# A change to a kernel

A Trainium2 kernel in raw Bass. Each change is traced through the code before it is run; then its result is given, and at the end why.

## The inputs

From the reference program:

~~~python
D_MODEL = 1024
BATCH = 1
SEQ = 512
DEPTH = 2
DEC_BATCH = 8
DEC_SEQ = 1
PAST_LEN = 2048
PAGE_SIZE = 128
N_A = DEPTH // 2
N_B = DEPTH - N_A
PLE_DIM = 256
EPS = 1e-6
GLA_HEADS = 4
GLA_DK = D_MODEL // 2
GLA_DV = D_MODEL
GLA_HK = GLA_DK // GLA_HEADS
GLA_HV = GLA_DV // GLA_HEADS
GATE_RANK = 16
GATE_NORM = 16.0
CHUNK = 64
GLA_IN = 2 * GLA_DK + 2 * GLA_DV + GATE_RANK
SB_HEADS = 16
SB_HD = D_MODEL // SB_HEADS
SB_WIDTH = SB_HEADS * SB_HD
Q_BLOCK = 128
SB_BIAS_INIT = -8.0
kernel_name = 'yoco_gla_stickbreaking_step'
_drawn_inputs = setup_inputs
def setup_inputs(seed: int = 0) -> dict:
    key = jax.random.key(seed)
    ks = jax.random.split(key, 24)
    n_pages = PAST_LEN // PAGE_SIZE
    n_pool = (DEC_BATCH * n_pages * 5) // 4
    def nrm(k, shape, scale=1.0):
        return jax.random.normal(k, shape, jnp.float32) * scale
    perm = jax.random.permutation(ks[5], n_pool)[:DEC_BATCH * n_pages]
    page_table = perm.reshape(DEC_BATCH, n_pages).astype(jnp.int32)
    return {
        'x_prompt': nrm(ks[0], (BATCH, SEQ, D_MODEL)),
        'x_sample': nrm(ks[1], (DEC_BATCH, DEC_SEQ, D_MODEL)),
        'state_gla': nrm(ks[2], (N_A, DEC_BATCH, GLA_HEADS, GLA_HK, GLA_HV), 0.3),
        'cache_k': nrm(ks[3], (n_pool, PAGE_SIZE, SB_HEADS, SB_HD)),
        'cache_v': nrm(ks[4], (n_pool, PAGE_SIZE, SB_HEADS, SB_HD)),
        'page_table': page_table,
        'p_prompt': nrm(ks[6], (DEPTH, BATCH, SEQ, PLE_DIM)),
        'p_sample': nrm(ks[7], (DEPTH, DEC_BATCH, DEC_SEQ, PLE_DIM)),
        'g_pre': 1.0 + nrm(ks[8], (DEPTH, D_MODEL), 0.05),
        'w_ple_gate': nrm(ks[9], (DEPTH, D_MODEL, D_MODEL), D_MODEL ** -0.5),
        'w_ple_up': nrm(ks[10], (DEPTH, PLE_DIM, D_MODEL), 0.5 * PLE_DIM ** -0.5),
        'g_ple': 1.0 + nrm(ks[11], (DEPTH, D_MODEL), 0.05),
        'gla_w_in': nrm(ks[12], (N_A, D_MODEL, GLA_IN), D_MODEL ** -0.5),
        'gla_w_gk2': nrm(ks[13], (N_A, GATE_RANK, GLA_DK), GATE_RANK ** -0.5),
        'gla_b_gk': nrm(ks[14], (N_A, GLA_DK), 0.1),
        'gla_g_out': 1.0 + nrm(ks[15], (N_A, GLA_HV), 0.05),
        'gla_w_out': nrm(ks[16], (N_A, GLA_DV, D_MODEL), 0.5 * GLA_DV ** -0.5),
        'g_kv': 1.0 + nrm(ks[17], (D_MODEL,), 0.05),
        'w_kv': nrm(ks[18], (D_MODEL, 2 * SB_WIDTH), D_MODEL ** -0.5),
        'sb_w_in': nrm(ks[19], (N_B, D_MODEL, 2 * SB_WIDTH), D_MODEL ** -0.5),
        'sb_bias': SB_BIAS_INIT + nrm(ks[22], (N_B, SB_HEADS), 0.3),
        'sb_w_out': nrm(ks[20], (N_B, SB_WIDTH, D_MODEL), 0.5 * SB_WIDTH ** -0.5),
        'g_final': 1.0 + nrm(ks[21], (D_MODEL,), 0.05),
    }
def setup_inputs(seed=0):
    import zlib
    import numpy as np
    out = dict(_drawn_inputs(seed))
    spreads = {}
    factors = {'cache_k': 8.0,
     'cache_v': 7.744,
     'g_ple': 8.0,
     'gla_g_out': 4.168,
     'sb_w_in': 8.0,
     'sb_bias': 8.0,
     'sb_w_out': 7.562}
    for name, (base, spread) in spreads.items():
        noise = np.random.default_rng([zlib.crc32(name.encode()), seed]).standard_normal(out[name].shape)
        drawn = base * np.exp(spread * noise) if base else spread * noise
        out[name] = __import__('jax').numpy.asarray(drawn.astype(out[name].dtype))
    for name, factor in factors.items():
        out[name] = (out[name] * factor).astype(out[name].dtype)
    return out
~~~

## The kernel

This version passes the check below. Parts that the changes do not touch are left out, as marked.

~~~python
import concourse.bass as bass
from concourse import mybir
from contextlib import ExitStack
F32 = mybir.dt.float32
F32R = mybir.dt.float32r
BF16 = mybir.dt.bfloat16
I32 = mybir.dt.int32
ALU = mybir.AluOpType
ACT = mybir.ActivationFunctionType
AX = mybir.AxisListType
P = 128
D = 1024
KT = D // P
NP_TOK = 512
NS = 8
T = NP_TOK + NS
H2 = T // 2
TB = NP_TOK // P
PLE = 256
EPS = 1e-6
GH, HK, HV = 4, 128, 256
# ... lines 22 to 25 left out
SH, HD = 16, 64
NPG = 16
# ... lines 28 to 30 left out
SW = 32
# ... lines 32 to 34 left out
for _name, _n, _per in (("gk", 2, 1), ("q", 4, 1), ("k", 4, 1), ("v", 8, 1), ("g", 8, 1),
                        ("wo0", 8, 1), ("ple0", 8, 1), ("q1", 8, 1), ("g1", 8, 1), ("K", 8, 1), ("V", 8, 1),
                        ("wo1", 8, 1), ("ple1", 8, 1)):
    PHASES[_name] = (_j, _n, _m)
    _j += _n
    _m += 1 if _name == "gk" else _n * _per
NJOBS = _j
# ... lines 42 to 48 stand in the diff
S_BLOCKS = [(name, k) for name, n in S_STAGES for k in range(n)]
S_FIRST = {name: sum(n for _, n in S_STAGES[:i]) for i, (name, _) in enumerate(S_STAGES)}
S_DONE = {name: S_FIRST[name] + n for name, n in S_STAGES}
S_BANK = {"qk": 2, "v": 6, "g": 2, "wo": 5, "up": 6, "ple": 7, "q1": 5}
S_WIDE = S_FIRST["q1"]
NSB = len(S_BLOCKS)
# ... lines 55 to 66 left out
SLOT_OF = [i % 8 if i < S_WIDE else (i - S_WIDE) % 4 for i in range(NSB)]
# ... lines 68 to 73 left out
for _e, _s in enumerate(SLOT_OF):
# ... lines 75 to 77 left out
QUAD = 4
PAIR_BUF, PAIR_TURN = {}, {}
for _p in range(1, NJOBS // 2):
    _first = PHASES[UNSPLIT[0]][0] // 2
    _native = _first <= _p < PHASES["K"][0] // 2
    PAIR_BUF[_p] = (1, 0, 2, 3)[(_p - _first) % 4] if _native else _p % 2
    PAIR_TURN[_p] = sum(b == PAIR_BUF[_p] for b in PAIR_BUF.values())
# ... lines 85 to 97 stand in the diff
    for name, (j0, n, m0) in PHASES.items():
        if j0 <= job < j0 + n:
            return name
    raise ValueError(job)
def tiles_through(job):
    if job < PHASES["q"][0]:
        return 1
    j0, _, m0 = PHASES[phase_of(job)]
# ... lines 106 to 111 left out
    return sum(not unsplit(j) for j in range(job + 1))
# ... lines 113 to 117 left out
    return sum(on_pool(i) for i in range(n))
# ... lines 119 to 122 left out
    return sum(on_act(i) for i in range(n))
# ... lines 124 to 133 left out
class Steps:
    def __init__(self, engine, sem):
        self.engine, self.sem, self.n = engine, sem, 0
    def did(self, ins):
        self.n += 1
        ins.then_inc(self.sem, 1)
    def wait(self):
        self.engine.wait_ge(self.sem, self.n)
    def then(self, ins):
        self.did(ins)
        self.wait()
def build(nc, x_prompt, x_sample, state_gla, cache_k, cache_v, page_table, p_prompt, p_sample,
# ... lines 146 to 148 left out
    with ExitStack() as ctx:
        top = [(nc.sbuf_base + 63) // 64 * 64]
        def at(name, shape, dt, offset):
            return nc.alloc_sbuf_tensor_at(name, shape, dt, offset=offset)
        def size(shape, dt=F32):
            n = 2 if dt == BF16 else 4
            for s in shape[1:]:
                n *= s
            return (n + 63) // 64 * 64
        def new(name, shape, dt=F32):
            t = at(name, shape, dt, top[0])
            top[0] += size(shape, dt)
            assert top[0] <= nc.sbuf_usable_end, (name, top[0] - nc.sbuf_usable_end)
            return t
        hT = new("hT", [P, KT, T])
# ... lines 164 to 171 stand in the diff
        rstd = new("rstd", [P, T])
        ident = new("ident", [P, P])
        ones = new("ones", [P, P])
        identb = new("identb", [P, P], BF16)
        maskneg = new("maskneg", [P, P], BF16)
# ... lines 177 to 179 left out
        hmask, gmask, smask = new("hmask", [P, SH]), new("gmask", [P, 8]), new("smask", [P, 2])
        biasrow = new("biasrow", [1, P])
        biasbc = new("biasbc", [P, SH])
        nbiasbc = new("nbiasbc", [P, SH])
# ... lines 184 to 196 left out
        offA = top[0]
# ... lines 198 to 216 left out
        offB = off_phase
# ... lines 218 to 247 left out
        q1T = new("q1T", [P, KT, NP_TOK])
        K1T = new("K1T", [P, KT, T])
        assert top[0] <= off_phase
        top[0] = offB + 2 * size([P, KT, T])
        g1T = new("g1T", [P, KT, T])
        off_V1 = top[0]
        V1 = new("V1", [P, TB, D])
        assert end_gla <= nc.sbuf_usable_end
        off_slots = nc.sbuf_usable_end // 64 * 64 - 4 * D * 4
        assert off_slots >= off_gla and off_slots + D * 4 >= top[0]
        slot += [at(f"slot{4 + i}", [P, D], F32, off_slots + (1 + i) % 4 * D * 4) for i in range(4)]
        w_lo_k0 = at("w_lo_k0", [P, 1024], F32R, off_work)[:]
# ... lines 260 to 280 stand in the diff
        bank = [pp[i // 2][:, i % 2, :] for i in range(8)]
        sA = {name: bank[b][:, 0:HV] for name, b in S_BANK.items()}
        sB, sC = bank[3], bank[2]
        def chunk_bank(c):
# ... lines 285 to 291 left out
        def S(name):
            if name not in sems:
                sems[name] = ctx.enter_context(nc.semaphore(name))
            return sems[name]
        block = ctx.enter_context(nc.Block())
        def weight_pair_source(p):
            name = phase_of(2 * p)
            o = (2 * p - PHASES[name][0]) * P
            w, c0 = {"q": (gla_w_in[0], 0), "k": (gla_w_in[0], 512), "v": (gla_w_in[0], 1024),
# ... lines 301 to 330 left out
        def last_tile(name):
            j0, n, _ = PHASES[name]
            return tiles_through(j0 + n - 1)
# ... lines 334 to 338 left out
        def _(sp):
# ... lines 340 to 348 left out
            def slot_free(e):
# ... lines 350 to 360 left out
                else:
                    sp.wait_ge(S("v_used"), (before - NSB - NPAGES) // QUAD + 1)
            def load_block(i):
                name, k = S_BLOCKS[i]
                w, c0 = {"qk": (gla_w_in[0], 0), "v": (gla_w_in[0], 1024), "g": (gla_w_in[0], 2048), "wo": (gla_w_out[0], 0),
                         "up": (w_ple_up[0], 0), "ple": (w_ple_gate[0], 0), "q1": (sb_w_in[0], 0)}[name]
                slot_free(i)
                sp.dma_start(slot[SLOT_OF[i]][:], w[k * P:(k + 1) * P, c0:c0 + D]).then_inc(S(f"slot_in{SLOT_OF[i]}"), 16)
# ... lines 369 to 377 left out
            def load_page(n):
# ... lines 379 to 381 left out
                if s == 8 and SLOT_TURN[NSB + n] == 1:
                    sp.wait_ge(S("sq_summed"), 3 * KT)
                    sp.wait_ge(S("mm"), tiles_through(PHASES["K"][0]))
                src = cache_k if n < NPAGES else cache_v
                sp.dma_start(slot[s][:], src[bass.ds(idx, 1)].rearrange("o t h d -> (o t) (h d)")).then_inc(S(f"slot_in{s}"), 16)
            def query_everywhere(b):
# ... lines 388 to 391 left out
                sp.dma_start(qb[:, b % 2, :], q_rows[b:b + 1, :].to_broadcast([P, D])).then_inc(S(f"qb_in{b % 2}"), 16)
            sp.wait_ge(S("ptab_in"), 16)
            for n in range(2 * NPAGES):
# ... lines 395 to 402 left out
                    query_everywhere(n // NPG + 1)
                if n == FEW + 4:
                    sp.wait_ge(S("o_mm"), GH)
# ... lines 406 to 412 stand in the diff
                sp.wait_ge(S("y_done"), b + 1)
                sp.dma_start(y_prompt[0, b * P:(b + 1) * P, :], ystage[:, b, :]).then_inc(S("results"), 16)
            sp.wait_ge(S("y_done"), TB // 2 + 1)
            sp.dma_start(y_sample[:, 0, :], ysrow[:, :]).then_inc(S("results"), 16)
# ... lines 417 to 419 left out
            sp.wait_ge(S("kv_ss"), 16 * 4)
# ... lines 421 to 424 left out
        def _(pool):
            own = Steps(pool, S("pool_steps"))
            own.then(nc.gpsimd.memset(ident[:], 0.0))
            nc.gpsimd.affine_select(out=ident[:], in_=ident[:], compare_op=ALU.not_equal, fill=1.0, base=0,
                                    pattern=[[-1, P]], channel_multiplier=1).then_inc(S("ident"), 1)
# ... lines 430 to 435 left out
            own.wait()
# ... lines 437 to 449 left out
            own.wait()
# ... lines 451 to 457 left out
            def sum_squares(n):
# ... lines 459 to 461 left out
                if n % KT == 0:
                    pool.wait_ge(S("kv_ss"), 64)
# ... lines 464 to 469 left out
            def multiply_pages(job):
                for n in pages_at(job):
                    if on_pool(n):
# ... lines 473 to 475 left out
                        nc.gpsimd.tensor_tensor(slot[s][:], slot[s][:], qb[:, (n // NPG) % 2, :],
                                                ALU.mult).then_inc(S("k_mul_pool"), 1)
            pool.wait_ge(S("s_used"), S_WIDE)
            nc.gpsimd.memset(attT[:], 0.0).then_inc(S("att_zero"), 1)
            for j in range(PHASES["v"][0], PHASES["K"][0]):
# ... lines 481 to 490 stand in the diff
        def _(act):
            own = Steps(act, S("act_steps"))
            def load_pair(p):
# ... lines 494 to 496 left out
                if (unsplit(2 * p) and p >= whole0 + 4) or (p >= 2 and not unsplit(2 * p) and unsplit(2 * p - 4)):
                    act.wait_ge(S("mm"), tiles_through(2 * (p - 4) + 1))
                elif PAIR_BUF[p] >= 2:
                    act.wait_ge(S("mm"), tiles_through(2 * whole0 - 1))
# ... lines 501 to 504 left out
            def split_hi(j):
# ... lines 506 to 512 left out
                if j >= 2:
                    act.wait_ge(S("mm"), tiles_through(PHASES["K"][0] - 3 if unsplit(j - 2) else j - 2))
                if j == 3:
                    act.wait_ge(S("w_split"), 2)
                raw, hi, _ = split_views(j)
                nc.scalar.copy(hi, raw).then_inc(S("w_hi"), 1)
                if j % 2 == 0 and j and j != PHASES["K"][0]:
                    load_pair(p + 1)
            def x_hi(n, src):
                g = x_gain(n)
                dst = x_whole(n) if n // KT in xn else x_parts(n)[0]
                if g is None:
                    nc.scalar.copy(dst, src).then_inc(S("x_hi"), 1)
                else:
                    nc.scalar.activation(dst, src, ACT.Copy, scale=g).then_inc(S("x_hi"), 1)
# ... lines 528 to 635 left out
            def sum_page(job):
                for n in filter(on_act, pages_at(job - 1)):
                    act.wait_ge(S("k_mul_pool"), pool_pages(n + 1))
                    b = n // NPG
                    for h in range(SH):
                        part = slot[SLOT_OF[NSB + n]][:, h * HD:(h + 1) * HD]
                        ins = nc.scalar.activation(part, part, ACT.Copy,
# ... lines 643 to 663 left out
            def o_rms(h):
                own.wait()
                cols = slice(TB * h, TB * h + TB)
# ... lines 667 to 681 left out
                    act.wait_ge(S("mm"), last_tile("g"))
# ... lines 683 to 720 left out
                act.wait_ge(S("evac"), tiles_through(j))
# ... lines 722 to 728 left out
            for u in range(8):
# ... lines 730 to 732 left out
                act.wait_ge(S("evac"), tiles_through(j))
# ... lines 734 to 743 left out
            def kv_tile(t):
# ... lines 745 to 752 left out
                if t % 4 == 0 and t:
                    act.wait_ge(S("kv_ss"), 16 * (t // 4))
                nc.scalar.copy(sqacc[0:NS, (t % 4) * P:(t % 4 + 1) * P], bank[5][0:NS, 0:P]).then_inc(S("kv_out"), 1)
                act.wait_ge(S("kv_out"), t + 1)
# ... lines 757 to 759 left out
                if t % 4 == 3:
                    out = (k_sample if t < 8 else v_sample)[:, 0].rearrange("b h d -> b (h d)")
                    c0 = (u - 3) * P
                    act.dma_start(out[:, c0:c0 + 512], sqacc[0:NS, 0:512]).then_inc(S("kv_ss"), 16)
                if t == 15:
                    act.dma_start(v_prompt[0].rearrange("(b p) h d -> p b (h d)", p=P), V1[:, :, :]).then_inc(S("v_st"), 16)
            def sample_sigmoids(g):
                act.wait_ge(S("z_t"), g + 1)
                c = slice(g * 512, (g + 1) * 512)
                nc.scalar.activation(scum[:, c], bank[SBANKS[g]], ACT.Sigmoid, bias=nbiascol[:], scale=-HD ** -0.5)
                nc.scalar.activation(ssig[:, c], bank[SBANKS[g]], ACT.Sigmoid, bias=biascol[:],
                                     scale=HD ** -0.5).then_inc(S("s1_sig"), 1)
            def sample_weights_out(g):
# ... lines 773 to 797 stand in the diff
                    loads_at(j)
                    sum_page(j)
                    if i == 7:
                        split_hi(j + 1)
                    act.wait_ge(S("evac"), tiles_through(j))
                    if i >= 2:
                        act.wait_ge(S("silu"), i - 1)
                    sigmoid_tile(16 + i, g1T[:, i, :], work[:, 2 + i % 2, :])
                    if i >= 4:
                        x_hi(4 * KT + 2 * i - 8, hT[:, 2 * i - 8, :])
                        x_hi(4 * KT + 2 * i - 7, hT[:, 2 * i - 7, :])
                    if i == 4:
                        for g in range(4):
                            sample_sigmoids(g)
                    if i == 6:
                        for g in range(4):
                            sample_weights_out(g)
# ... lines 815 to 850 stand in the diff
                act.wait_ge(S("evac"), tiles_through(j))
                if u == 0:
                    for c in range(2):
                        embedding(c, 3 + c, pT1, bank[4 + c])
                        nc.scalar.copy(pT1[:, c, NP_TOK:T], bank[6 + c][:, 0:NS]).then_inc(S("p_out"), 1)
                x_hi(6 * KT + u, hT[:, u, :])
                square(3 * KT + u, hT[:, u, :])
            for u in range(8):
# ... lines 859 to 862 left out
                act.wait_ge(S("evac"), tiles_through(j))
# ... lines 864 to 866 left out
                if u:
# ... lines 868 to 870 left out
                    nc.scalar.copy(ysrow[:, k * P:(k + 1) * P], bank[7][0:NS, 0:P]).then_inc(S("y_out"), 1)
# ... lines 872 to 875 left out
            nc.scalar.activation(ytok[0:NS, TB:TB + 1], ysum[0:NS, TB:TB + 1], ACT.Sqrt, bias=epsc[0:NS],
                                 scale=1.0 / D).then_inc(S("y_root"), 1)
            act.wait_ge(S("y_rstd"), 2)
            act.wait_ge(S("y_last"), 1)
            for b in range(TB // 2, TB):
                nc.scalar.activation(ystage[:, b, :], ystage[:, b, :], ACT.Copy,
                                     scale=ytok[:, b:b + 1]).then_inc(S("y_scaled"), 1)
                act.wait_ge(S("y_scaled"), b - TB // 2 + 1)
                act.dma_start(y_prompt[0, b * P:(b + 1) * P, :], ystage[:, b, :]).then_inc(S("results"), 16)
        @block.vector
        def _(dve):
            own = Steps(dve, S("dve_steps"))
            def split_lo(j):
                if j >= NJOBS or unsplit(j):
                    return
                dve.wait_ge(S("w_hi"), splits_through(j))
                raw, hi, lo = split_views(j)
                nc.vector.tensor_tensor(lo, raw, hi.bitcast(F32), ALU.subtract).then_inc(S("w_split"), 1)
            def x_lo(n, src):
                dve.wait_ge(S("x_hi"), n + 1)
                hi, lo = x_parts(n)
                g = x_gain(n)
                if g is None:
                    nc.vector.tensor_tensor(lo, src, hi.bitcast(F32), ALU.subtract).then_inc(S("x_ready"), 1)
                else:
                    nc.vector.scalar_tensor_tensor(lo, src, g, hi.bitcast(F32), ALU.mult,
                                                   ALU.subtract).then_inc(S("x_ready"), 1)
# ... lines 903 to 910 left out
                nc.vector.tensor_tensor(like(dst), src, like(rstd[:]), ALU.mult).then_inc(S("evac"), 1)
# ... lines 912 to 951 left out
            src, _ = product_of(0)
            nc.vector.tensor_tensor(sqacc[0:RANK, 0:NP_TOK], src[0:RANK], rstd[0:RANK, 0:NP_TOK], ALU.mult).then_inc(S("evac"), 1)
# ... lines 954 to 968 left out
                nc.vector.scalar_tensor_tensor(qT[:, h, :], src, HK ** -0.5, like(rstd[:]), ALU.mult, ALU.mult).then_inc(S("evac"), 1)
# ... lines 970 to 1037 left out
            def score_pages(job, part=0, parts=1):
                pages = pages_at(job - 1)
                for n in pages[len(pages) * part // parts:len(pages) * (part + 1) // parts]:
                    if on_act(n):
                        continue
                    at, b = slot[SLOT_OF[NSB + n]][:], n // NPG
# ... lines 1044 to 1065 left out
            def state_steps(h, chunks):
# ... lines 1067 to 1069 left out
                for c in chunks:
# ... lines 1071 to 1073 left out
                    if c == 0:
                        ins = nc.vector.tensor_copy(states[:, 0, :], kv)
                    else:
                        dve.wait_ge(S("st_step"), h * NCH + c)
                        ins = nc.vector.scalar_tensor_tensor(states[:, c, :], states[:, c - 1, :],
# ... lines 1079 to 1092 left out
                nc.vector.tensor_tensor(gT[:, u, :], src, work[:, 2 + u % 2, 0:NP_TOK], ALU.mult).then_inc(S("evac"), 1)
# ... lines 1094 to 1123 left out
                nc.vector.tensor_tensor(like(hT[:, u, :]), src, like(hT[:, u, :]), ALU.add).then_inc(S("evac"), 1)
# ... lines 1125 to 1163 left out
            def sample_gate(b):
                dve.wait_ge(S("sf_mm"), b + 1)
                both = g1T[:, :, NP_TOK + 2 * b:NP_TOK + 2 * b + 2]
                nc.vector.tensor_tensor(both, both, bank[6].rearrange("p (k s n) -> p k s n", k=KT, s=2)[:, :, :, 0],
                                        ALU.mult).then_inc(S("so1_used"), 1)
            for i in range(24):
# ... lines 1170 to 1179 left out
                if i < 8:
# ... lines 1181 to 1187 left out
                    nc.vector.tensor_tensor(g1T[:, u, :], g1T[:, u, :], work[:, 2 + u % 2, :], ALU.mult).then_inc(S("silu"), 1)
# ... lines 1189 to 1196 left out
                if i == 8:
                    own.did(nc.vector.tensor_reduce(hmask[:], ident[:].rearrange("p (g h) -> p h g", h=SH), AX.X, ALU.add))
                    own.then(nc.vector.tensor_reduce(gmask[:], ident[:].rearrange("p (g h) -> p g h", h=SH), AX.X, ALU.add))
                    nc.vector.tensor_reduce(smask[:], gmask[:].rearrange("p (g s) -> p s g", s=2), AX.X,
                                            ALU.add).then_inc(S("masks_s"), 1)
                if i == 4:
                    nc.vector.memset(scum[:, PAST:PAST + 1], 1.0)
                    dve.wait_ge(S("s1_sig"), 4)
                    own.then(nc.vector.tensor_tensor_scan(scum[:, PAST - 1::-1], scum[:, PAST - 1::-1],
                                                          ones[:, 0:1].to_broadcast([P, PAST]), 1.0, ALU.mult, ALU.mult))
                    nc.vector.tensor_tensor(ssig[:], ssig[:], scum[:, 1:PAST + 1], ALU.mult).then_inc(S("a_s"), 1)
            for i in range(2):
# ... lines 1209 to 1255 stand in the diff
                add_residual(j, u)
                x_lo(6 * KT + u, hT[:, u, :])
            for u in range(8):
                j = PHASES["ple1"][0] + u
# ... lines 1260 to 1264 left out
                nc.vector.tensor_scalar(g1T[:, u, :], hT[:, u, :], gcol[:, GFINAL + u:GFINAL + u + 1], None,
                                        ALU.mult).then_inc(S("y_t"), 1)
# ... lines 1267 to 1271 left out
            nc.vector.tensor_copy(ystage[:, :, D - P:D], bank[6].rearrange("p (b n) -> p b n", b=TB)).then_inc(S("y_last"), 1)
            nc.vector.tensor_copy(ysrow[:, D - P:D], bank[7][0:NS, 0:P]).then_inc(S("y_last"), 1)
            dve.wait_ge(S("y_rstd"), 2)
            dve.wait_ge(S("y_last"), 2)
            for b in range(TB // 2):
                nc.vector.tensor_scalar(ystage[:, b, :], ystage[:, b, :], ytok[:, b:b + 1], None,
                                        ALU.mult).then_inc(S("y_done"), 1)
            nc.vector.tensor_scalar(ysrow[:, :], ysrow[:, :], ytok[0:NS, TB:TB + 1], None, ALU.mult).then_inc(S("y_done"), 1)
        @block.tensor
        def _(pe):
            pe.wait_ge(S("consts"), 1)
            pe.wait_ge(S("vec_in"), 96)
            nc.tensor.transpose(bank[7][:, 0:NVEC], vrows[:, :], ident[0:NVEC, 0:NVEC]).then_inc(S("gcol_t"), 1)
# ... lines 1285 to 1292 left out
            def s_rows(name, hs, part=0, parts=1):
                n = dict(S_STAGES)[name]
                out = sA[name]
                for k in range(n * part // parts, n * (part + 1) // parts):
# ... lines 1297 to 1300 left out
                    for g in range(GH):
                        if name == "qk":
                            cols = w[:].rearrange("p (s h n) -> p h s n", s=2, h=GH)[:, g]
                            dst = out[SW * g:SW * (g + 1), :].rearrange("p (s n) -> p s n", s=2)
                        else:
                            cols, dst = w[:, g * HV:(g + 1) * HV], out[SW * g:SW * (g + 1), :]
                        last = nc.tensor.matmul(dst, x, cols, start=(k == 0), stop=(k == n - 1), skip_group_check=True)
                    last.then_inc(S("s_used"), 1)
            def product(j, x0, wait_x=False, tiles=range(KT)):
# ... lines 1310 to 1315 left out
                    pe.wait_ge(S("evac"), tiles_before(j))
# ... lines 1317 to 1332 left out
                _, wh, wl = split_views(j)
# ... lines 1334 to 1629 left out
            def kv_transposes(t):
                pe.wait_ge(S("evac"), PHASES["K"][2] + t + 1)
                if t:
                    pe.wait_ge(S("kv_out"), t)
                token_major(K1T[:, t, :] if t < 8 else work[:, 2 + t % 2, :], S("kv_t"))
            def sample_scores_back(g):
# ... lines 1636 to 1639 left out
                for c in range(4):
                    last = nc.tensor.transpose(bank[SBANKS[g]][:, c * P:(c + 1) * P], zall[:, g * 4 + c, :], ident[:])
                last.then_inc(S("z_t"), 1)
            def sample_weights_back(g):
                if g == 0:
                    pe.wait_ge(S("a_s"), 1)
                for c in range(4):
# ... lines 1647 to 1686 stand in the diff
                    n = (TB - kb) * P
                    for e in range(2):
                        h, r = 2 * i + e, e * HD
                        last = nc.tensor.matmul(bank[5][r:r + HD, kb * P:NP_TOK], V1[:, kb, h * HD:(h + 1) * HD],
                                                pat[e][:, AO[kb]:AO[kb] + n], start=(kb == 0), stop=(kb == TB - 1),
                                                skip_group_check=True)
                last.then_inc(S("o_p"), 1)
            def value_quad(m0):
                b, j0 = m0 // NPG, m0 % NPG
                e0 = NSB + NPAGES + m0
                for e in range(e0, e0 + QUAD):
                    pe.wait_ge(S(f"slot_in{SLOT_OF[e]}"), 16 * SLOT_TURN[e])
                if j0 == 0 and b and b % 2 == 0:
                    pe.wait_ge(S("so1_used"), b // 2)
                for t in range(2):
                    for g in range(QUAD):
                        c = ((j0 + g) * NS // 2 + b // 2) * ZC + b % 2 * SH
                        last = nc.tensor.matmul(pp[3][32 * g:32 * g + 32, t, :], zs[:, c:c + 32],
                                                slot[SLOT_OF[e0 + g]][:, t * 512:(t + 1) * 512],
                                                start=(j0 == 0 and b % 2 == 0), stop=(j0 == NPG - QUAD and b % 2 == 1),
                                                skip_group_check=True)
                last.then_inc(S("v_used"), 1)
# ... lines 1709 to 1716 left out
            for i in range(24):
# ... lines 1718 to 1726 left out
                    pe.wait_ge(S("zs_pad"), 1)
                if i >= 8:
                    if i > 8 and (i - 8) % PER_TWO == 0:
# ... lines 1730 to 1753 stand in the diff
            for c in range(2):
                embedded(pin1, c, 4 + c)
                nc.tensor.transpose(bank[6 + c][:, 0:NS], ps1[:, c * P:(c + 1) * P],
                                    ident[0:NS, 0:NS]).then_inc(S("pt"), 1)
# ... lines 1758 to 1767 left out
            pe.wait_ge(S("evac"), tiles_through(PHASES["ple1"][0] + 6))
# ... lines 1769 to 1795 left out
~~~

## The check

Each version is built for the chip and then run in the instruction-level simulator with its race detector on. The run must end, and the outputs must be finite and agree with the reference within bounds. A version can fail by a data race, a semaphore race, a deadlock, NaN or inf, wrong values, a read of memory that it has not written, or a refusal by the build. The simulator fills memory that was never written with NaN and refuses most reads of bytes that still belong to an earlier tile. The race detector takes semaphore waits and drains, with what follows from them, as order. Queue order serves between TensorE's matmuls and transposes, except in the row-tile case below; on another engine it does not order a compute instruction's write after an earlier compute instruction's read, whatever the distance. It also counts as data races, when nothing orders them, two engines on one PSUM bank and 32-partition quadrant, reads included; two matmuls from different row tiles of one tiling mode into one bank and quadrant; and two Pool instructions in which different Q7 cores both read or both write the same 16 partitions, the cores being counted from each operand's start partition. A wait on an engine's compute instruction covers its earlier compute instructions. Most reads of SBUF or PSUM bytes last written under another tensor's name are refused, padding included.

## Change 1, to the kernel above

~~~diff
--- before.py
+++ after.py
@@ -42,7 +42,7 @@
 WITH_SAMPLES = ("g1", "K", "V", "wo1", "ple1")
 UNSPLIT = ("wo0", "ple0", "q1", "g1")
 GFINAL, GOUT, BGK, NVEC = 40, 48, 50, 54
-X_SETS = ("A", "B", "A", "B", "B", "B", "A")
+X_SETS = ("A", "B", "A", "B", "B", "A", "B")
 X_GAIN = (0, GOUT, 16, 8, 32, None, 24)
 X_SPLIT = (0, 4, 5, 6)
 S_STAGES = (("qk", 8), ("v", 8), ("g", 8), ("wo", 8), ("up", 2), ("ple", 8), ("q1", 8))
@@ -85,13 +85,15 @@
 assert PHASES[UNSPLIT[0]][0] // 2 % 2 == 1
 ZC = 3 * SH
 ZW = NPG * NS // 2 * ZC
-ZBANKS = ((1, 256, (1,)), (0, 512, (0, 2)), (2, 512, (3,)))
-ZB = {0: (0, 0), 2: (0, P), 1: (1, 0), 3: (2, 0)}
+HSTEPS = (((3,), (0, 2)), ((0, 2), (0, 2)), ((1,), (1, 5)))
+ZCOL = {0: 0, 2: P, 1: 0, 3: 0}
+SIG_AT = {(0, 0): 1, (0, 1): 2, (1, 0): 3, (2, 0): 4, (1, 1): 5, (2, 1): 6}
+PAIRS = SH // 2
 PSEG = {0: 0, 2: 128, 1: 512, 3: 768}
 SEG = {0: 0, 2: 129, 1: 514, 3: 771}
 NZ = P * (1 + 2 + 3 + 4)
-PAIR_AT = {0: 2, 1: 3, 2: 4, 4: 5, 6: 6, 8: 7}
 AB = {0: (3, 0), 1: (4, 0), 3: (4, 384), 2: (1, 256)}
+AB_LAST = {0: (0, 0), 1: (2, 0), 3: (2, 384), 2: (1, 0)}
 AO = {0: 0, 1: 512, 3: 896, 2: 1024}
 SBANKS = (6, 7, 4, 5)
 def phase_of(job):
@@ -164,8 +166,7 @@
         off_raw = top[0]
         w_raw = new("w_raw", [P, 2, 2048])
         off_split = top[0]
-        w_hi = [new(f"w_hi{i}", [P, 1024], F32R) for i in range(2)]
-        w_lo = [new(f"w_lo{i}", [P, 1024], F32R) for i in range(2)]
+        w_hi, w_lo = zip(*[(new(f"w_hi{i}", [P, 1024], F32R), new(f"w_lo{i}", [P, 1024], F32R)) for i in range(2)])
         off_work = top[0]
         work = new("work", [P, 4, T])
         sqacc = new("sqacc", [P, T])
@@ -260,21 +261,22 @@
         slot.append(work[:, 0:2, :].rearrange("p a b -> p (a b)")[:, 0:D])
         w_up1 = at("w_up1", [P, 2, D], F32, off_V1)
         pT1 = at("pT1", [P, 2, T], F32, off_V1 + size([P, 2, D]))
-        pin1 = at("pin1", [P, TB, PLE], F32, offA)
-        ps1 = at("ps1", [NS, PLE], F32, offA + size([P, TB, PLE]))
-        ystage = at("ystage", [P, TB, D], F32, offB)
-        ysrow = at("ysrow", [NS, D], F32, offB + size([P, TB, D]))
+        pin1 = at("pin1", [P, TB, PLE], F32, offB)
+        ps1 = at("ps1", [NS, PLE], F32, offB + size([P, TB, PLE]))
+        ystage = at("ystage", [P, TB, D], F32, offA)
+        ysrow = at("ysrow", [NS, D], F32, offA + size([P, TB, D]))
         zs = at("zs", [P, ZW], F32, off_zq)
         ob = at("ob", [P, D], F32, off_zq + size([P, ZW]))
         assert size([P, ZW]) + size([P, D]) <= offA - off_zq
         ssig = at("ssig", [P, PAST], F32, off_zq + size([P, NPG, P]))
         scum = at("scum", [P, PAST + 1], F32, off_V1)
         pz = size([P, NZ + 4])
-        psig = [at(f"psig{i}", [P, NZ], F32, offB + i * pz) for i in range(2)]
+        psig_at = (offB, offB + pz, off_split + 8192, off_work + 2 * size([P, T]))
+        psig = [at(f"psig{i}", [P, NZ], F32, o) for i, o in enumerate(psig_at)]
+        assert pz <= 8192 and 2 * size([P, T]) + pz <= size([P, 4, T]) + size([P, T])
         pcum = [at(f"pcum{i}", [P, NZ + 4], F32, offB + (2 + i) * pz) for i in range(2)]
         pat = [at(f"pat{i}", [P, NZ], F32, offB + (4 + i) * pz) for i in range(2)]
         assert 6 * pz <= 2 * size([P, KT, T])
-        qz = [at(f"qz{i}", [P, 2, NP_TOK], F32, off_split + (0, 2, 1, 3)[i] * 4096) for i in range(4)]
         w_unsplit = [w_raw[:, 0, :], w_raw[:, 1, :]] + [at(f"w_unsplit{i}", [P, 2048], F32, off_split + i * 8192)[:] for i in range(2)]
         q_rows = nc.dram_tensor("q_rows", (NS, D), F32).ap()
         pp = [ctx.enter_context(nc.psum_tensor(f"pp{i}", [P, 2, 512], F32)) for i in range(4)]
@@ -406,7 +408,7 @@
                     sp.wait_ge(S("st_out"), 16 * GH)
                     sp.dma_start(w_up0[:, :, :], w_ple_up[0].rearrange("(k p) n -> p k n", p=P)).then_inc(S("up_in"), 16)
                 load_page(n)
-            sp.wait_ge(S("z_p"), len(ZBANKS) * SH)
+            sp.wait_ge(S("at_t"), SH - 2)
             sp.dma_start(pin1[:, :, :], p_prompt[1, 0].rearrange("(b p) d -> p b d", p=P)).then_inc(S("p1_in"), 16)
             sp.dma_start(ps1[:, :], p_sample[1, :, 0, :]).then_inc(S("p1_in"), 16)
             for b in range(TB // 2):
@@ -481,10 +483,6 @@
                 multiply_pages(j)
             pool.wait_ge(S("a_t"), 4)
             nc.gpsimd.memset(zs[:].rearrange("p (n k h) -> p n k h", k=3, h=SH)[:, :, 1], 0.0).then_inc(S("zs_pad"), 1)
-            for i in range(4):
-                pool.wait_ge(S("mm"), last_tile("V") - (1 if i < 2 else 0))
-                nc.gpsimd.memset(qz[i][HD:P, 0, :], 0.0)
-                nc.gpsimd.memset(qz[i][0:HD, 1, :], 0.0).then_inc(S("qz_zero"), 1)
             for n in range(3 * KT, 5 * KT):
                 sum_squares(n)
         @block.scalar
@@ -773,25 +771,25 @@
                 act.wait_ge(S("a_t"), g + 1)
                 nc.scalar.copy(zs[:, g * 16 * ZC:(g + 1) * 16 * ZC].rearrange("p (n k h) -> p n k h", k=3, h=SH)[:, :, 0:3:2],
                                bank[SBANKS[g]].rearrange("p (n k h) -> p n k h", k=2, h=SH)).then_inc(S("zs_out"), 1)
-            def head_sigmoids(h):
-                if h >= 2:
-                    act.wait_ge(S("at_t"), h - 1)
-                for e, (bk, cols, blocks) in enumerate(ZBANKS):
-                    act.wait_ge(S("z_p"), h * len(ZBANKS) + e + 1)
-                    for q in blocks:
-                        c0, n = ZB[q][1], (q + 1) * P
-                        nc.scalar.activation(pcum[h % 2][:, SEG[q]:SEG[q] + n], bank[bk][:, c0:c0 + n], ACT.Sigmoid,
-                                             bias=nbiasbc[:, h:h + 1], scale=-HD ** -0.5)
-                    p0 = PSEG[blocks[0]]
-                    nc.scalar.activation(psig[h % 2][:, p0:p0 + cols], bank[bk][:, 0:cols], ACT.Sigmoid,
-                                         bias=biasbc[:, h:h + 1], scale=HD ** -0.5).then_inc(S("sig_p"), 1)
-            def pair_queries(i):
-                if i < 4:
-                    act.wait_ge(S("mm"), last_tile("V") - (1 if i < 2 else 0))
-                else:
-                    act.wait_ge(S("z_p"), len(ZBANKS) * 2 * (i - 3))
-                nc.scalar.copy(qz[i % 4][0:HD, 0, :], q1T[0:HD, i, :])
-                nc.scalar.copy(qz[i % 4][HD:P, 1, :], q1T[HD:P, i, :]).then_inc(S("qz"), 1)
+            def sigmoids(p, e, x):
+                h = 2 * p + x
+                blocks, banks = HSTEPS[e]
+                if e == 0 and x == 0:
+                    if p:
+                        act.wait_ge(S("a_first"), p)
+                    if p >= 2:
+                        act.wait_ge(S("at_t"), 2 * (p - 1))
+                if e == 1 and p:
+                    act.wait_ge(S("a_p"), h - 1)
+                act.wait_ge(S("z_p"), 6 * p + 2 * e + x + 1)
+                z, A, C = bank[banks[x]], psig[2 * (p % 2) + x], pcum[x]
+                for q in blocks:
+                    c0, n = ZCOL[q], (q + 1) * P
+                    nc.scalar.activation(C[:, SEG[q]:SEG[q] + n], z[:, c0:c0 + n], ACT.Sigmoid,
+                                         bias=nbiasbc[:, h:h + 1], scale=-HD ** -0.5)
+                p0, cols = PSEG[blocks[0]], sum((q + 1) * P for q in blocks)
+                nc.scalar.activation(A[:, p0:p0 + cols], z[:, 0:cols], ACT.Sigmoid, bias=biasbc[:, h:h + 1],
+                                     scale=HD ** -0.5).then_inc(S("sig_p"), 1)
             for i in range(24):
                 j = PHASES["g1"][0] + i
                 if i < 8:
@@ -815,36 +813,47 @@
                 if 8 <= i < 23:
                     split_hi(j + 1)
                 if i == 23:
-                    pair_queries(0)
-                    head_sigmoids(0)
+                    sigmoids(0, 0, 0)
+                    sigmoids(0, 0, 1)
                 if i >= KV_LAG + 8:
                     kv_tile(i - KV_LAG - 8)
             for t in range(16 - KV_LAG, 16):
                 kv_tile(t)
-            pair_queries(1)
             def head_weights(h):
                 act.wait_ge(S("at_t"), h + 1)
                 if h >= 2:
                     act.wait_ge(S("o_p"), h // 2)
-                nc.scalar.copy(pat[h % 2][:, 1024:1280], bank[1][:, 256:512])
-                nc.scalar.copy(pat[h % 2][:, 512:1024], bank[4])
-                nc.scalar.copy(pat[h % 2][:, 0:512], bank[3]).then_inc(S("at_act"), 1)
-            for h in range(SH):
-                if h + 1 < SH:
-                    head_sigmoids(h + 1)
-                head_weights(h)
-                if h in PAIR_AT:
-                    pair_queries(PAIR_AT[h])
-                if h == 12:
-                    act.wait_ge(S("z_p"), len(ZBANKS) * 12)
+                at = AB_LAST if h == SH - 1 else AB
+                for kb, n in ((2, 256), (1, 512), (0, 512)):
+                    bk, c0 = at[kb]
+                    ins = nc.scalar.copy(pat[h % 2][:, AO[kb]:AO[kb] + n], bank[bk][:, c0:c0 + n])
+                    if kb == 2:
+                        ins.then_inc(S("at_b1"), 1)
+                ins.then_inc(S("at_act"), 1)
+            act.wait_ge(S("kv_ss"), 64)
+            for p in range(PAIRS + 1):
+                if 0 < p < PAIRS:
+                    sigmoids(p, 0, 0)
+                    sigmoids(p, 0, 1)
+                if p:
+                    head_weights(2 * p - 2)
+                if p < PAIRS:
+                    for x in range(2):
+                        sigmoids(p, 1, x)
+                        sigmoids(p, 2, x)
+                if p == PAIRS - 2:
                     split_hi(PHASES["wo1"][0])
-            act.wait_ge(S("o_p"), SH // 2)
+                if p:
+                    head_weights(2 * p - 1)
+            act.wait_ge(S("so1_used"), NS // 2)
+            act.wait_ge(S("u1_out"), KT - 1)
+            for i in range(KT - 1):
+                x_hi(5 * KT + i, g1T[:, i, :])
+            act.wait_ge(S("o_p"), PAIRS)
             act.wait_ge(S("v_st"), 16)
             act.dma_start(w_up1[:, :, :], w_ple_up[1].rearrange("(k p) n -> p k n", p=P)).then_inc(S("up_in"), 16)
-            act.wait_ge(S("so1_used"), NS // 2)
             act.wait_ge(S("u1_out"), KT)
-            for i in range(KT):
-                x_hi(5 * KT + i, g1T[:, i, :])
+            x_hi(6 * KT - 1, g1T[:, KT - 1, :])
             for u in range(8):
                 j = PHASES["wo1"][0] + u
                 split_hi(j + 1)
@@ -1209,47 +1218,60 @@
                 for q in range(TB):
                     c = SEG[q] + (q + 1) * P
                     own.did(nc.vector.memset(pcum[i][:, c:c + 1], 1.0))
-            def head_scans(h):
-                C = pcum[h % 2]
-                for e, (_, _, blocks) in enumerate(ZBANKS):
-                    dve.wait_ge(S("sig_p"), h * len(ZBANKS) + e + 1)
-                    for q in blocks:
-                        n, s = (q + 1) * P, SEG[q]
-                        rev = C[:, s + n - 1:s - 1:-1] if s else C[:, n - 1::-1]
-                        own.did(nc.vector.tensor_tensor_scan(rev, rev, ones[:, 0:1].to_broadcast([P, n]), 1.0,
-                                                             ALU.mult, ALU.mult))
-            def head_products(h):
-                A, C = psig[h % 2], pcum[h % 2]
-                own.wait()
-                for q in range(TB):
+            def scans(x, blocks):
+                C = pcum[x]
+                for q in blocks:
+                    n, s = (q + 1) * P, SEG[q]
+                    rev = C[:, s + n - 1:s - 1:-1] if s else C[:, n - 1::-1]
+                    own.did(nc.vector.tensor_tensor_scan(rev, rev, ones[:, 0:1].to_broadcast([P, n]), 1.0,
+                                                         ALU.mult, ALU.mult))
+            def products(p, x, blocks):
+                A, C = psig[2 * (p % 2) + x], pcum[x]
+                for q in blocks:
                     n, s = (q + 1) * P, SEG[q]
                     a = A[:, PSEG[q]:PSEG[q] + n]
                     last = nc.vector.tensor_tensor(a, a, C[:, s + 1:s + n + 1], ALU.mult)
-                last.then_inc(S("a_p"), 1)
+                return last
+            def first_blocks(p):
+                for x in range(2):
+                    dve.wait_ge(S("sig_p"), 6 * p + SIG_AT[0, x])
+                    scans(x, (3,))
+                own.wait()
+                products(p, 0, (3,))
+                products(p, 1, (3,)).then_inc(S("a_first"), 1)
+            def other_blocks(p, x):
+                dve.wait_ge(S("sig_p"), 6 * p + SIG_AT[1, x])
+                scans(x, (0, 2))
+                dve.wait_ge(S("sig_p"), 6 * p + SIG_AT[2, x])
+                scans(x, (1,))
+                own.wait()
+                products(p, x, (0, 2, 1)).then_inc(S("a_p"), 1)
             def gate_pair(i):
                 dve.wait_ge(S("o_p"), i + 1)
                 nc.vector.tensor_tensor(g1T[:, i, 0:NP_TOK], bank[5], g1T[:, i, 0:NP_TOK], ALU.mult).then_inc(S("u1_out"), 1)
             sample_rows(1)
-            head_scans(0)
+            first_blocks(0)
             sample_gate(1)
-            head_products(0)
-            for h in range(SH):
-                if h == 8:
+            for p in range(PAIRS):
+                if p == PAIRS // 2:
                     sample_rows(2)
-                if h % 2 == 0 and h:
-                    gate_pair(h // 2 - 1)
-                if h + 1 < SH:
-                    head_scans(h + 1)
-                    if h == 8:
-                        sample_gate(2)
-                    head_products(h + 1)
-                if h == 12:
+                if p:
+                    first_blocks(p)
+                if p == PAIRS // 2:
+                    sample_gate(2)
+                if p >= 2:
+                    gate_pair(p - 2)
+                other_blocks(p, 0)
+                other_blocks(p, 1)
+                if p == PAIRS - 2:
                     split_lo(PHASES["wo1"][0])
             sample_rows(3)
-            gate_pair(SH // 2 - 1)
+            gate_pair(PAIRS - 2)
             sample_gate(3)
-            for i in range(KT):
+            for i in range(KT - 1):
                 x_lo(5 * KT + i, g1T[:, i, :])
+            gate_pair(PAIRS - 1)
+            x_lo(6 * KT - 1, g1T[:, KT - 1, :])
             for u in range(8):
                 j = PHASES["wo1"][0] + u
                 split_lo(j + 1)
@@ -1647,40 +1669,56 @@
                     j = g * 4 + c
                     last = nc.tensor.transpose(bank[SBANKS[g]][:, c * P:(c + 1) * P], ssig[:, j * P:(j + 1) * P], ident[:])
                 last.then_inc(S("a_t"), 1)
-            def scores(h):
-                i = h // 2
-                if h == 0:
-                    pe.wait_ge(S("evac"), last_tile("V"))
-                pe.wait_ge(S("qz"), i + 1)
-                pe.wait_ge(S("qz_zero"), min(i + 1, 4))
-                if h >= 2:
-                    pe.wait_ge(S("at_act"), h - 1)
-                for e, (bk, _, blocks) in enumerate(ZBANKS):
-                    if h:
-                        pe.wait_ge(S("sig_p"), (h - 1) * len(ZBANKS) + e + 1)
+            def scores(p, e):
+                blocks, banks = HSTEPS[e]
+                if e == 0:
+                    if p:
+                        pe.wait_ge(S("sig_p"), 6 * (p - 1) + SIG_AT[1, 1])
+                    else:
+                        pe.wait_ge(S("evac"), last_tile("V"))
+                if e == 1:
+                    pe.wait_ge(S("sig_p"), 6 * p + SIG_AT[0, 1])
+                if e == 2:
+                    if p:
+                        pe.wait_ge(S("sig_p"), 6 * p)
+                        pe.wait_ge(S("at_b1"), 2 * p - 1)
+                    else:
+                        pe.wait_ge(S("kv_out"), 16)
+                    if p >= 2:
+                        pe.wait_ge(S("u1_out"), p - 1)
+                for x in range(2):
                     for q in blocks:
-                        c0, n = ZB[q][1], (q + 1) * P
-                        nc.tensor.matmul(bank[bk][:, c0 + n - P:c0 + n], identb[:], maskneg[:],
+                        c1 = ZCOL[q] + (q + 1) * P
+                        nc.tensor.matmul(bank[banks[x]][:, c1 - P:c1], identb[:], maskneg[:],
                                          start=(q != 2), stop=False, skip_group_check=True)
-                    for q in blocks:
-                        c0, n = ZB[q][1], (q + 1) * P
-                        last = nc.tensor.matmul(bank[bk][:, c0:c0 + n], qz[i % 4][:, h % 2, q * P:(q + 1) * P],
-                                                K1T[:, i, 0:n], start=False, stop=True, skip_group_check=True)
-                    last.then_inc(S("z_p"), 1)
+                for q in blocks:
+                    c0, n = ZCOL[q], (q + 1) * P
+                    for x in range(2):
+                        r = x * HD
+                        ins = nc.tensor.matmul(bank[banks[x]][:, c0:c0 + n], q1T[r:r + HD, p, q * P:(q + 1) * P],
+                                               K1T[r:r + HD, p, 0:n], start=False, stop=True, skip_group_check=True)
+                        if q == blocks[-1]:
+                            ins.then_inc(S("z_p"), 1)
             def weights_back(h):
+                p, x = h // 2, h % 2
+                at = AB_LAST if h == SH - 1 else AB
                 pe.wait_ge(S("a_p"), h + 1)
-                if h:
+                if h and h < SH - 1:
                     pe.wait_ge(S("at_act"), h)
                 for kb in (0, 1, 3, 2):
-                    bk, c0 = AB[kb]
-                    if bk == ZBANKS[0][0] and h + 1 < SH:
-                        pe.wait_ge(S("sig_p"), (h + 1) * len(ZBANKS) + 1)
+                    bk, c0 = at[kb]
+                    if kb == 2 and x:
+                        if p + 1 < PAIRS:
+                            pe.wait_ge(S("sig_p"), 6 * (p + 1) + SIG_AT[2, 0])
+                        pe.wait_ge(S("at_b1"), h)
                     for q in range(kb, TB):
                         last = nc.tensor.transpose(bank[bk][:, c0 + (q - kb) * P:c0 + (q - kb + 1) * P],
-                                                   psig[h % 2][:, PSEG[q] + kb * P:PSEG[q] + (kb + 1) * P], ident[:])
+                                                   psig[2 * (p % 2) + x][:, PSEG[q] + kb * P:PSEG[q] + (kb + 1) * P], ident[:])
                 last.then_inc(S("at_t"), 1)
             def values(i):
                 pe.wait_ge(S("at_act"), 2 * i + 2)
+                if i + 1 < PAIRS:
+                    pe.wait_ge(S("sig_p"), 6 * (i + 1) + SIG_AT[2, 1])
                 if i:
                     pe.wait_ge(S("u1_out"), i)
                 for kb in range(TB):
@@ -1730,24 +1768,32 @@
                         sample_features((i - 8) // PER_TWO - 1)
                     value_quad(QUAD * (i - 8))
                 if i == 23:
-                    scores(0)
+                    scores(0, 0)
                     sample_features(1)
                 if i >= KV_LAG + 8:
                     kv_transposes(i - KV_LAG - 8)
             for t in range(16 - KV_LAG, 16):
                 kv_transposes(t)
-            for h in range(SH):
-                if h + 1 < SH:
-                    scores(h + 1)
-                if h == 0:
-                    pe.wait_ge(S("kv_out"), 16)
-                if h == 8:
+            for p in range(PAIRS):
+                if p:
+                    scores(p, 0)
+                if p >= 2:
+                    values(p - 2)
+                if p == PAIRS // 2:
                     sample_features(2)
-                weights_back(h)
-                value_quad(QUAD * (16 + h))
-                if h % 2:
-                    values(h // 2)
+                if p:
+                    weights_back(2 * p - 2)
+                scores(p, 1)
+                scores(p, 2)
+                value_quad(QUAD * (16 + 2 * p))
+                if p:
+                    weights_back(2 * p - 1)
+                value_quad(QUAD * (17 + 2 * p))
+            values(PAIRS - 2)
+            weights_back(SH - 2)
             sample_features(3)
+            weights_back(SH - 1)
+            values(PAIRS - 1)
             pe.wait_ge(S("so1_used"), NS // 2)
             pe.wait_ge(S("p1_in"), 32)
             pe.wait_ge(S("u1_out"), KT)
~~~

### Trace

**Step 1. The hunks in order.**
- `X_SETS`: sets 5 (wo1) and 6 (ple1) swap regions. wo1 operands go to A, ple1 operands to B.
- Constants: `HSTEPS`, `ZCOL`, `SIG_AT`, `PAIRS=8` and `AB_LAST` replace `ZBANKS`, `ZB` and `PAIR_AT`.
- `w_hi`/`w_lo` interleave: hi0, lo0, hi1, lo1 at off_split +0, +4096, +8192, +12288.
- `pin1`, `ps1` move to offB; `ystage`, `ysrow` to offA; `psig` has four buffers; `qz` goes.
- SP: the pin1 load waits for `at_t` 14 instead of `z_p`.
- Pool: the qz memsets go, and `qz_zero` with them.
- ACT: `sigmoids(p,e,x)`, `head_weights` with `at_b1`, a `kv_ss` wait, and x_hi of set 5 cut 7+1.
- DVE: `first_blocks` (`a_first`), `other_blocks` (`a_p`), and gates one pair later.
- PE: scores by row tiles of 64 into banks 0/2 and 1/5; values one pair later; the last head in banks 0, 2, 1.

**Step 2. Space.** NZ=1280, so psig takes 5120 bytes and pz = 5136 rounded up to 5184. `pz <= 8192` holds. size([P,T]) = 2112; 4224+5184 = 9408 against 8320+2112 = 10432. psig[3] covers off_work+4224..9344: work[:,2:4] and the first 256 columns of sqacc. Slot 8 takes only off_work+0..4096. No overlap.

**Step 3. Does the interleave break the change from unsplit to split weights?** If the phases start at job 0, g1 is 50..57 and K starts at 58. Pair 27 is in buffer 2 (off_split), pair 28 (jobs 56, 57) in buffer 3 (+8192). `split_hi(59)` waits only for `tiles_through(PHASES["K"][0] - 3)`, job 55, yet w_hi1 is now in buffer 3, which job 57 reads. ACT calls it at i=8. At i=7 ACT ran `act.wait_ge(S("evac"), tiles_through(j))` with j=57, and an evacuated tile has finished its matmuls. That closes it. w_lo0 is now in buffer 2 and is next used by job 60. In the other direction, buffers 2 and 3 wait for `tiles_through(2 * whole0 - 1)`, which covers any layout.

**Step 4. psig[2] and psig[3] against earlier users.** Both are first written by sigmoids(1,0,x), after z_p 7 and 8. PE issues those scores after all V products and kv_transposes(15), so reads of w_hi1, w_lo1 and work[:,2:4] are done. The sample DMAs read sqacc; there are four, and `act.wait_ge(S("kv_ss"), 64)` stands before the loop. Afterwards, split_hi(75) writes w_hi1 over psig[2] once ACT has passed at_t 16. split_hi(74) at p=6 writes w_hi0, outside psig[2]. The squares and Pool's sums come later still.

**Step 5. Scores: are PSUM bits and row tiles right?** e=0: the mask writes columns 384:512 with start, then the product covers 0:512, overwriting 0:384 and adding at 384:512. e=1: block 0's mask at 0:128 has start, block 2's mask at 384:512 has none and finds clear bits; products fill 0:128 and 128:512. e=2: mask 128:256, product 0:256. Rows 0:64 write only banks 0 and 1, rows 64:128 only 2 and 5, so different row tiles never share a bank. Mask matmuls use the whole array, another tiling mode. Both operands start at the same partition, 0 or 64. The Trainium skill (TensorE) says matmuls complete in program order, so z_p counts 6p+2e+x+1 name the right matmul.

**Step 6. Sigmoid counts.** ACT order is (0,0),(0,1),(1,0),(2,0),(1,1),(2,1), counts 1..6, as in SIG_AT. scores(p,0) waits for 6(p-1)+5, covering both e=1 readers. scores(p,1) waits for 6p+2. scores(p,2) waits for 6p, for at_b1 2p-1 (head 2p-2 out of bank 1), and for p≥2 u1_out p-1 (gate p-2 out of bank 5). For p=0, kv_out 16 guards.

**Step 7. First trips, for deadlock.** p=0: scores(0,0) at i=23, sigmoids 1 and 2, a_first 1, then sample_gate(1), which quad 16 needs (so1_used 2). sample_features(1) follows scores(0,0) on PE, so no cycle. p=1: scores(1,0) on sig 5; weights_back(0) on a_p 1; sigmoids(1,0,·) on a_first 1; head_weights(0) on at_t 1; scores(1,2) on at_b1 1; weights_back(1) on sig 10, which needs scores(1,2), issued earlier. p=2: values(0) on at_act 2 and sig 12; head_weights(2) on o_p 1 and at_t 3; gate_pair(0) on o_p 1; scores(2,2) on u1_out 1. All are met.

**Step 8. Middle trip p=4.** sample_rows(2) precedes first_blocks(4); quads through 23 are done at p=3. values(2) needs u1_out 2, from DVE at p=3. sample_features(2) then leads to sample_gate(2), and quad 24 waits for so1_used 3. sigmoids(4,1,0) waits for a_p 7 (head 6), so pcum[0] is free; sigmoids(4,0,·) waits for a_first 4 and at_t 6, so psig[0:2] from pair 2 is free.

**Step 9. Can bank 1 collide?** weights_back(2p-2) writes bank 1 without its own sig wait at kb=2. Its a_p wait implies DVE passed SIG_AT[2,0] of that pair, and at_act covers the previous head's copy. The odd head waits for sig 6(p+1)+4 and at_b1 h. Bank 5: values(i) waits for sig 6(i+1)+6 and u1_out i. Ordered.

**Step 10. Last trip.** After the loop: values(6) with u1_out 6, then weights_back(14) with a_p 15 and at_act 14, then sample_features(3), then weights_back(15) with no at_act wait. It writes banks 0 and 2, free since a_p 16 implies sig 48, and bank 1 after at_b1 15. head_weights(15) reads (1,0), (2,0), (0,0); kb=3 at column 384 is inside the 512-wide copy. pat[1] is free by o_p 7. values(7) waits for at_act 16 and u1_out 7. DVE does gate_pair(6), sample_gate(3), seven x_lo, then gate_pair(7); ACT's seven x_hi need so1_used 4 and u1_out 7 only. No cycle.

**Step 11. DVE hazards.** Scans are counted by `own` and waited for before the products. Scans of the next pair follow sigmoids that waited for a_first or a_p, so pcum rewrites come after its reads. The 1.0 columns 128, 513, 770, 1283 are outside sigmoid writes.

**Step 12. Regions A and B.** `pin1`+`ps1` take offB..5120, over psig[0] alone, last read for head 12; `at_t` 14 covers it. Set 6 writes B after wo1's first evac, hence after the pin1 transposes and values(7). Set 5 writes A after at_t 16, beyond every q1T/K1T matmul. ystage covers A in ple1, after the wo1 products. The staging of K's prompt rows is left out, so whether a store still reads A cannot be read here.

**Step 13. Names.** `at` inside head_weights and weights_back is local to them. Tuples from zip index as before. wo1 still has gain None.

**Step 14. Weighing.** No fault was found. The riskiest new access is w_hi1 over buffer 3 with a wait two jobs short, closed by ACT's evac wait at i=7; next is bank 5's sharing, closed by the `u1_out` and `sig_p` waits. What remains is unseen lines around the A region and detector treatment of row tiles. The forecast is a pass.

Verdict before the run: it passes the check (chance of passing: 84 in 100).

### Result

The version passed the check. It also gave the right result on a Trainium2 chip.

## Why change 1 passed

A near version failed with a data race:

~~~text
RaceCondition: Single-core race (core 0)
WRITE(xb_lo_131) without proper synchronization with prior op READ(pat0_157) which is PE instruction #2991, but this WRITE is only synchronized with PE instructions through #2990.
Prior Instruction I-11157 :  PE Matmult wait:S[u1_out]>=7 out=[dt.float32@pp2_set+512:[[1024, 64], [1, 512]]] in=[dt.float32@pat0_157_set:[[1280, 128], [1, 512]], dt.float32@V1_135_set+896:[[4096, 128], [1, 64]]] start_tensor_calc=True stop_tensor_calc=False tile_size=(128, 64) tile_position=(0, 0) 
[cut]
~~~

From that version to this one:

~~~diff
--- before.py
+++ after.py
@@ -43,5 +43,5 @@
 UNSPLIT = ("wo0", "ple0", "q1", "g1")
 GFINAL, GOUT, BGK, NVEC = 40, 48, 50, 54
-X_SETS = ("A", "B", "A", "B", "B", "B", "A")
+X_SETS = ("A", "B", "A", "B", "B", "A", "B")
 X_GAIN = (0, GOUT, 16, 8, 32, None, 24)
 X_SPLIT = (0, 4, 5, 6)
@@ -262,8 +262,8 @@
         w_up1 = at("w_up1", [P, 2, D], F32, off_V1)
         pT1 = at("pT1", [P, 2, T], F32, off_V1 + size([P, 2, D]))
-        pin1 = at("pin1", [P, TB, PLE], F32, offA)
-        ps1 = at("ps1", [NS, PLE], F32, offA + size([P, TB, PLE]))
-        ystage = at("ystage", [P, TB, D], F32, offB)
-        ysrow = at("ysrow", [NS, D], F32, offB + size([P, TB, D]))
+        pin1 = at("pin1", [P, TB, PLE], F32, offB)
+        ps1 = at("ps1", [NS, PLE], F32, offB + size([P, TB, PLE]))
+        ystage = at("ystage", [P, TB, D], F32, offA)
+        ysrow = at("ysrow", [NS, D], F32, offA + size([P, TB, D]))
         zs = at("zs", [P, ZW], F32, off_zq)
         ob = at("ob", [P, D], F32, off_zq + size([P, ZW]))
@@ -409,5 +409,5 @@
                     sp.dma_start(w_up0[:, :, :], w_ple_up[0].rearrange("(k p) n -> p k n", p=P)).then_inc(S("up_in"), 16)
                 load_page(n)
-            sp.wait_ge(S("z_p"), 6 * PAIRS)
+            sp.wait_ge(S("at_t"), SH - 2)
             sp.dma_start(pin1[:, :, :], p_prompt[1, 0].rearrange("(b p) d -> p b d", p=P)).then_inc(S("p1_in"), 16)
             sp.dma_start(ps1[:, :], p_sample[1, :, 0, :]).then_inc(S("p1_in"), 16)
~~~

The tight place is the tail. DVE runs `for i in range(KT - 1): x_lo(5*KT + i, ...)` before `gate_pair(PAIRS - 1)`, so these seven writes follow no wait on `o_p` 8. `values(PAIRS - 1)` may still be reading `pat`, which lies at `offB + (4 + i) * pz`. `X_SETS = ("A", "B", "A", "B", "B", "A", "B")` puts set 5 in A, where q1T and K1T are finished: ACT passed `at_t` 16 before its first `x_hi`, and the scores precede those transposes.

The near version kept set 5 in B. Its message names a write of `xb_lo_131` against PE instruction #2991, a read of `pat0_157` with `V1_135_set+896`. Since 896 = 14 × 64, and the wait is `u1_out` 7, this is head 14 in values(7), block kb=0. The written tile is likely one of the seven early ones.

The other two hunks follow from the swap. pin1 and ps1 leave A for 5120 bytes over psig[0], last read for head 12, so `at_t` 14 covers them; ystage and ysrow go to A. Set 6 enters B only after a wo1 evacuation, and PE issues wo1 behind values(7) and the pin1 transposes. The rule is the check's: another engine's write needs a wait that covers the earlier read.

The trace in hindsight. The forecast was right. Step 12 decided it, with step 10: the seven early operand tiles precede gate_pair(7), and "Set 5 writes A after at_t 16" keeps them off `pat`. Step 12 names values(7) only for set 6, and step 14 ranks the w_hi1 overlay and bank 5 as riskiest, whereas the near version's race lay in the operand region. The recounts hold: 5184 and 9408 bytes, sig 10, 12 and 48, `so1_used` 2 and 3, `at_t` 14. Step 3 assumed jobs counted from 0; step 12 left open whether a store still reads A. The pass settles that doubt and the row-tile doubt for the checker; the chip run gave the right result.

To carry over. When a last pipeline stage is deferred and the next phase's operand writes move ahead of it, check which region those writes occupy against every buffer the deferred matmuls still read, and what wait covers those reads.
